# A change to a kernel

A Trainium2 kernel in Tile. Each change is traced through the code before it is run; then its result is given, and at the end why.

## The inputs

From the reference program:

~~~python
D_MODEL = 1024
BATCH = 1
SEQ = 256
DEPTH = 1
N_MIXERS = 2
D_FF = 4 * D_MODEL
EPS = 1e-6
GLA_HEADS = 4
GLA_DK = D_MODEL // 2
GLA_DV = D_MODEL
GLA_HEAD_K = GLA_DK // GLA_HEADS
GLA_HEAD_V = GLA_DV // GLA_HEADS
GLA_GATE_RANK = 16
GLA_GATE_NORM = 16.0
GLA_CHUNK = 64
GLA_IN = 2 * GLA_DK + 2 * GLA_DV + GLA_GATE_RANK
FOX_HEADS = 16
FOX_HEAD_DIM = D_MODEL // FOX_HEADS
FOX_BLOCK = 128
FOX_IN = 3 * D_MODEL + FOX_HEADS + D_MODEL
DEPTH_2 = 2
GRID_W = 64
CTX_LEN = 256
N_MIXERS_2 = 4
HEAD_DIM = 64
ROPE_THETA = 10000.0
NA_HEADS = 16
NA_WIN_H = 8
NA_WIN_W = 16
GQA_HEADS = 16
GQA_KV_HEADS = 4
SWA_HEADS = 16
SWA_KV_HEADS = 2
SWA_WINDOW = 128
Q_BLOCK = 128
LRU_WIDTH = D_MODEL
LRU_BLOCKS = 16
LRU_BLOCK_DIM = LRU_WIDTH // LRU_BLOCKS
CONV_WIDTH = 4
LRU_C = 8.0
FFN_HIDDEN = ((8 * D_MODEL + 2) // 3 + 255) // 256 * 256
N_MOD = 6
MASK_VALUE = -1e30
N_NA_LAYERS = (DEPTH_2 + 3) // N_MIXERS_2
N_GQA_LAYERS = (DEPTH_2 + 2) // N_MIXERS_2
def setup_inputs(seed=0):
    out = dict(first_inputs(seed))
    for name, value in second_inputs(seed + 1).items():
        if name != "x":
            out[name + "_2"] = value
    return out
def setup_inputs(seed=0):
    import zlib
    import numpy as np
    out = dict(_drawn_inputs(seed))
    spreads = {}
    factors = {'norm_mix_2': 8.0,
     'norm_ffn_2': 6.633,
     'norm_final_2': 2.713,
     'na_rpb_2': 8.0,
     'gqa_q_gain_2': 8.0,
     'gqa_k_gain_2': 8.0}
    for name, (base, spread) in spreads.items():
        noise = np.random.default_rng([zlib.crc32(name.encode()), seed]).standard_normal(out[name].shape)
        drawn = base * np.exp(spread * noise) if base else spread * noise
        out[name] = __import__('jax').numpy.asarray(drawn.astype(out[name].dtype))
    for name, factor in factors.items():
        out[name] = (out[name] * factor).astype(out[name].dtype)
    return out
~~~

## The kernel

This version passes the check below.

~~~python
from contextlib import ExitStack
import numpy as np
import concourse.bass as bass
import concourse.tile as tile
from concourse import mybir
from concourse._compat import with_exitstack
F32 = mybir.dt.float32
F32R = mybir.dt.float32r
U8 = mybir.dt.uint8
AF = mybir.ActivationFunctionType
ALU = mybir.AluOpType
AX = mybir.AxisListType
P = 128
D = 1024
KD = D // P
S = 256
NT = S // P
EPS = 1e-6
NEG = -3.0e38
LEVELS = (1, 2, 4, 8, 16, 32, 64)
C_IDENT, C_TRI, C_NAM, C_COS, C_SIN, C_END = 0, 128, 256, 320, 448, 576
(V_MIX0, V_FFN0, V_MIXA, V_MIXB, V_FFNA, V_FFNB, V_C, V_CC) = range(8)
@with_exitstack
def net(ctx, tc, x, vecs, w_in, gk_up, g_onorm, w_out, ff1, ff2, final_norm, ctx_in,
        ada_w, ada_b, norm_final, ffn_in, ffn_out, na_qkv, na_rpb, na_o,
        gqa_qkv, q_gain, k_gain, gqa_o, cmat, cmask, out):
    nc = tc.nc
    V, A, G, T = nc.vector, nc.scalar, nc.gpsimd, nc.tensor
    sb = ctx.enter_context(tc.tile_pool(name="sb", bufs=1))
    ps = ctx.enter_context(tc.tile_pool(name="ps", bufs=1, space=bass.MemoryType.PSUM))
    ctr = [0]
    def nm(s):
        ctr[0] += 1
        return f"{s}_{ctr[0]}"
    def g4(shape, dt=F32):
        return sb.tile([P] + shape, dt, tag="g", bufs=NG, name=nm("g"))
    def g2(shape, dt=F32):
        return sb.tile([P] + shape, dt, tag="t", bufs=NT2, name=nm("t"))
    def col(n=8):
        return sb.tile([P, n], F32, tag="c", bufs=40, name=nm("c"))
    def acc(dt=F32):
        return ps.tile([P, 512], dt, tag="acc", bufs=4, name=nm("acc"))
    def mmt(dt=F32):
        return ps.tile([P, 512], dt, tag="mm", bufs=4, name=nm("mm"))
    NG, NT2 = 26, 14
    def const(shape, name, dt=F32):
        return sb.tile(shape, dt, name=name)
    cm = const([P, C_END], "cm")
    nc.sync.dma_start(out=cm, in_=cmat)
    ident = cm[:, C_IDENT:C_IDENT + P]
    tri = cm[:, C_TRI:C_TRI + P]
    xin = []
    for t in range(NT):
        xt = g4([D])
        nc.sync.dma_start(out=xt, in_=x[t * P:(t + 1) * P, :])
        xin.append(xt)
    vc = const([P, 8, KD], "vc")
    nc.sync.dma_start(out=vc, in_=vecs)
    masks = const([P, len(LEVELS), P], "masks", U8)
    mask_f = g4([len(LEVELS), P])
    nc.sync.dma_start(out=mask_f, in_=cmask)
    G.tensor_copy(out=masks, in_=mask_f)
    gkup = const([17, 512], "gkup")
    nc.sync.dma_start(out=gkup, in_=gk_up)
    identr = const([P, P], "identr", F32R)
    V.tensor_copy(out=identr, in_=ident)
    onesr = const([P, P], "onesr", F32R)
    ones_f = g2([P])
    V.memset(ones_f, 1.0)
    V.tensor_copy(out=onesr, in_=ones_f)
    def bcast_row(dst, src, n):
        nc.sync.dma_start(out=dst, in_=bass.AP(tensor=src.tensor, offset=src.offset, ap=[[0, P], [1, n]]))
    def fetch(parts):
        raw = sb.tile([P, 2048], F32, tag="raw", bufs=3, name=nm("raw"))
        o = 0
        for ap in parts:
            a, b = ap.shape[1], ap.shape[2]
            nc.sync.dma_start(out=raw[:, o:o + a * b].rearrange("p (a b) -> p a b", b=b), in_=ap)
            o += a * b
        return raw
    def split(raw, lo, n):
        h = sb.tile([P, n], F32R, tag="wh", bufs=4, name=nm("wh"))
        l = sb.tile([P, n], F32R, tag="wl", bufs=4, name=nm("wl"))
        A.copy(out=h, in_=raw[:, lo:lo + n])
        V.tensor_tensor(out=l, in0=raw[:, lo:lo + n], in1=h, op=ALU.subtract)
        return h, l
    def stream(parts):
        raw = fetch(parts)
        return [split(raw, 0, 1024), split(raw, 1024, 1024)]
    def krows(w, k0, nk, c0, ncol):
        return w[k0 * P:(k0 + nk) * P, c0:c0 + ncol].rearrange("(k p) n -> p k n", p=P)
    def mm3(o, lh, ll, rh, rl, first, last):
        T.matmul(o, lhsT=lh, rhs=rh, start=first, stop=False)
        T.matmul(o, lhsT=ll, rhs=rh, start=False, stop=False)
        T.matmul(o, lhsT=lh, rhs=rl, start=False, stop=last)
    mhalf = const([P, 8], "mhalf")
    G.memset(mhalf, -0.5)
    def inv_root(o, ms, n):
        G.tensor_scalar(out=ms, in0=ms, scalar1=EPS, scalar2=None, op0=ALU.add)
        G.tensor_tensor(out=o, in0=ms, in1=mhalf[:, 0:n], op=ALU.pow)
    def rstd_of(src):
        junk = g4([D])
        ms = col()
        A.activation(out=junk, in_=src, func=AF.Square, scale=1.0 / 32.0, accum_out=ms[:, 0:1])
        r = col()
        inv_root(r[:, 0:1], ms[:, 0:1], 1)
        return r[:, 0:1], junk
    def normed(src):
        r, xn = rstd_of(src)
        V.tensor_scalar(out=xn, in0=src, scalar1=r, scalar2=None, op0=ALU.mult)
        return xn
    def to_T(xns, dst, t0, scale, bias):
        n = P * len(xns)
        for k in range(KD):
            pt = mmt()
            for i, xn in enumerate(xns):
                T.transpose(out=pt[:, i * P:(i + 1) * P], in_=xn[:, k * P:(k + 1) * P], identity=ident)
            h, l = dst[k][:, 0, t0:t0 + n], dst[k][:, 1, t0:t0 + n]
            if bias is None:
                A.activation(out=h, in_=pt[:, :n], func=AF.Copy, scale=scale[:, k:k + 1])
                V.scalar_tensor_tensor(out=l, in0=pt[:, :n], scalar=scale[:, k:k + 1], in1=h,
                                       op0=ALU.mult, op1=ALU.subtract)
            else:
                r = g2([n])
                V.tensor_scalar(out=r, in0=pt[:, :n], scalar1=scale[:, k:k + 1], scalar2=bias[:, k:k + 1],
                                op0=ALU.mult, op1=ALU.add)
                A.copy(out=h, in_=r)
                V.tensor_tensor(out=l, in0=r, in1=h, op=ALU.subtract)
    def new_T(n):
        return [g4([2, n], F32R) for _ in range(KD)]
    scol = const([P, 2, KD], "scol")
    A.activation(out=scol, in_=vc[:, V_C:V_CC + 1, :], func=AF.Silu)
    modc = {}
    gates = {}
    def ada_chunk(L, j, both):
        v, half = j // 2, j % 2
        n_c = 2 if both else 1
        accs = [g2([512]) for _ in range(n_c)]
        for hf in range(2):
            raw = sb.tile([P, 4, 512], F32, tag="raw", bufs=3, name=nm("ada"))
            nc.sync.dma_start(out=raw, in_=krows(ada_w[L], 4 * hf, 4, 512 * j, 512))
            for ci in range(n_c):
                for kk in range(4):
                    k = 4 * hf + kk
                    if k == 0:
                        V.tensor_scalar(out=accs[ci], in0=raw[:, kk, :], scalar1=scol[:, ci, k:k + 1],
                                        scalar2=None, op0=ALU.mult)
                    else:
                        V.scalar_tensor_tensor(out=accs[ci], in0=raw[:, kk, :], scalar=scol[:, ci, k:k + 1],
                                               in1=accs[ci], op0=ALU.mult, op1=ALU.add)
            yield
        brow = sb.tile([1, 512], F32, tag="brow", bufs=1, name=nm("brow"))
        nc.sync.dma_start(out=brow, in_=ada_b[L:L + 1, 512 * j:512 * (j + 1)])
        for ci in range(n_c):
            a = accs[ci]
            G.tensor_tensor(out=a[0:1, :], in0=a[0:1, :], in1=brow, op=ALU.add)
            ah = g2([512], F32R)
            al = g2([512], F32R)
            A.copy(out=ah, in_=a)
            V.tensor_tensor(out=al, in0=a, in1=ah, op=ALU.subtract)
            pb = mmt()
            T.matmul(pb, lhsT=onesr, rhs=ah, start=True, stop=False)
            T.matmul(pb, lhsT=onesr, rhs=al, start=False, stop=True)
            if v in (2, 5):
                if half == 0:
                    gates[(L, ci, v)] = g4([D])
                A.copy(out=gates[(L, ci, v)][:, half * 512:(half + 1) * 512], in_=pb)
            else:
                if half == 0:
                    modc[(L, ci, v)] = const([P, KD], nm("mod"))
                row = g2([512])
                A.copy(out=row[0:1, :], in_=pb[0:1, :])
                with nc.allow_non_contiguous_dma(reason="column layout"):
                    for k in range(4):
                        nc.sync.dma_start(out=modc[(L, ci, v)][:, half * 4 + k:half * 4 + k + 1],
                                          in_=row[0:1, k * P:(k + 1) * P])
            if half == 1 and v in (1, 4):
                g = {(0, 1): V_MIXA, (1, 1): V_MIXB, (0, 4): V_FFNA, (1, 4): V_FFNB}[(L, v)]
                m = modc[(L, ci, v)]
                V.scalar_tensor_tensor(out=m, in0=m, scalar=1.0, in1=vc[:, g, :], op0=ALU.add, op1=ALU.mult)
        yield
    def ada_jobs(jobs):
        for L, j, both in jobs:
            yield from ada_chunk(L, j, both)
    def run(gen, n=1):
        for _ in range(n):
            next(gen, None)
    adaA = ada_jobs([(0, j, True) for j in range(4)])
    adaB = ada_jobs([(0, j, True) for j in range(4, 10)])
    adaC = ada_jobs([(0, j, True) for j in (10, 11)] + [(1, j, True) for j in range(4)]
                    + [(1, j, False) for j in range(4, 12)])
    xT = new_T(S)
    to_T([normed(t) for t in xin], xT, 0, vc[:, V_MIX0, :], None)
    def xs(T_, k, t0, n):
        return T_[k][:, 0, t0:t0 + n], T_[k][:, 1, t0:t0 + n]
    gkraw = g2([KD, 16])
    nc.sync.dma_start(out=gkraw, in_=krows(w_in, 0, KD, 3072, 16))
    gkh, gkl = g2([KD, 16], F32R), g2([KD, 16], F32R)
    A.copy(out=gkh, in_=gkraw)
    V.tensor_tensor(out=gkl, in0=gkraw, in1=gkh, op=ALU.subtract)
    pg = mmt()
    for k in range(KD):
        mm3(pg[0:16, :S], gkh[:, k, :], gkl[:, k, :], *xs(xT, k, 0, S), k == 0, k == KD - 1)
    gkT = const([32, S], "gkT")
    V.memset(gkT, 1.0)
    A.copy(out=gkT[0:16, :], in_=pg[0:16, :S])
    qT, kT = g4([4, S]), g4([4, S])
    for c in range(4):
        us = stream([krows(w_in, 0, KD, 256 * c, 256)])
        for f in range(2):
            pq = mmt()
            for k in range(KD):
                h, l = us[k // 4]
                o = (k % 4) * 256 + f * P
                mm3(pq[:, :S], h[:, o:o + P], l[:, o:o + P], *xs(xT, k, 0, S), k == 0, k == KD - 1)
            fi = 2 * c + f
            if fi < 4:
                A.mul(out=qT[:, fi, :], in_=pq[:, :S], mul=float(P) ** -0.5)
            else:
                A.copy(out=kT[:, fi - 4, :], in_=pq[:, :S])
    bT = g4([4, S])
    for t in range(NT):
        pz = mmt()
        T.matmul(pz, lhsT=gkT[0:17, t * P:(t + 1) * P], rhs=gkup, start=True, stop=True)
        e = g2([512])
        A.activation(out=e, in_=pz, func=AF.Abs)
        A.activation(out=e, in_=e, func=AF.Exp, scale=-1.0)
        A.activation(out=e, in_=e, func=AF.Ln, bias=1.0)
        la = g2([512])
        V.scalar_tensor_tensor(out=la, in0=pz, scalar=0.0, in1=e, op0=ALU.min, op1=ALU.subtract)
        pb = mmt()
        for h in range(4):
            T.matmul(pb[:, h * P:(h + 1) * P], lhsT=la[:, h * P:(h + 1) * P], rhs=tri, start=True, stop=True)
        A.copy(out=bT[:, :, t * P:(t + 1) * P], in_=pb.rearrange("p (h t) -> p h t", h=4))
    AT = [g2([4, P]) for _ in range(NT)]
    ATc = g2([4, P])
    def level_diag():
        for t in range(NT):
            pd = mmt()
            sl = slice(t * P, (t + 1) * P)
            for h in range(4):
                T.matmul(pd[:, h * P:(h + 1) * P], lhsT=kT[:, h, sl], rhs=qT[:, h, sl], start=True, stop=True)
            V.tensor_tensor(out=AT[t], in0=pd.rearrange("p (h t) -> p h t", h=4),
                            in1=ident.rearrange("p (o t) -> p o t", o=1).to_broadcast([P, 4, P]), op=ALU.mult)
    def level(li):
        s = LEVELS[li]
        nb = 4 * S // (2 * s)
        e = g4([nb, 2 * s])
        b = bT.rearrange("p h t -> p (h t)").rearrange("p (n w) -> p n w", w=2 * s)
        qv = qT.rearrange("p h t -> p (h t)").rearrange("p (n w) -> p n w", w=2 * s)
        kv = kT.rearrange("p h t -> p (h t)").rearrange("p (n w) -> p n w", w=2 * s)
        ref = b[:, :, s - 1:s].to_broadcast([P, nb, s])
        V.tensor_tensor(out=e[:, :, 0:s], in0=ref, in1=b[:, :, 0:s], op=ALU.subtract)
        V.tensor_tensor(out=e[:, :, s:2 * s], in0=b[:, :, s:2 * s], in1=ref, op=ALU.subtract)
        ef = e.rearrange("p n w -> p (n w)")
        A.activation(out=ef, in_=ef, func=AF.Exp)
        V.tensor_tensor(out=e[:, :, 0:s], in0=e[:, :, 0:s], in1=kv[:, :, 0:s], op=ALU.mult)
        V.tensor_tensor(out=e[:, :, s:2 * s], in0=e[:, :, s:2 * s], in1=qv[:, :, s:2 * s], op=ALU.mult)
        for t in range(NT):
            pl = mmt()
            for h in range(4):
                X = ef[:, h * S + t * P:h * S + (t + 1) * P]
                T.matmul(pl[:, h * P:(h + 1) * P], lhsT=X, rhs=X, start=True, stop=True)
            V.copy_predicated(out=AT[t], mask=masks[:, li:li + 1, :].to_broadcast([P, 4, P]),
                              data=pl.rearrange("p (h t) -> p h t", h=4))
    def level_cross():
        e = g4([4, S])
        V.tensor_tensor(out=e[:, :, 0:P], in0=bT[:, :, 0:P], in1=bT[:, :, P - 1:P].to_broadcast([P, 4, P]),
                        op=ALU.subtract)
        A.activation(out=e[:, :, 0:P], in_=e[:, :, 0:P], func=AF.Exp, scale=-1.0)
        A.activation(out=e[:, :, P:S], in_=bT[:, :, P:S], func=AF.Exp)
        V.tensor_tensor(out=e[:, :, 0:P], in0=e[:, :, 0:P], in1=kT[:, :, 0:P], op=ALU.mult)
        V.tensor_tensor(out=e[:, :, P:S], in0=e[:, :, P:S], in1=qT[:, :, P:S], op=ALU.mult)
        pl = mmt()
        for h in range(4):
            T.matmul(pl[:, h * P:(h + 1) * P], lhsT=e[:, h, 0:P], rhs=e[:, h, P:S], start=True, stop=True)
        A.copy(out=ATc, in_=pl.rearrange("p (h t) -> p h t", h=4))
    core = [level_diag] + [lambda li=li: level(li) for li in range(len(LEVELS))] + [level_cross]
    vtok, sg = [], []
    gon = const([P, 256], "gon")
    bcast_row(gon, g_onorm, 256)
    for part in range(2):
        ac = [[acc() for _ in range(2)] for _ in range(NT)]
        for kc in range(4):
            us = stream([krows(w_in, 2 * kc, 2, 1024 + 1024 * part, 1024)])
            for kk in range(2):
                k = 2 * kc + kk
                h, l = us[kk]
                for t in range(NT):
                    xh, xl = xs(xT, k, t * P, P)
                    for hf in range(2):
                        mm3(ac[t][hf], xh, xl, h[:, hf * 512:(hf + 1) * 512], l[:, hf * 512:(hf + 1) * 512],
                            k == 0, k == KD - 1)
            if core:
                core.pop(0)()
        for t in range(NT):
            d = g4([D])
            for hf in range(2):
                o = d[:, hf * 512:(hf + 1) * 512]
                if part == 0:
                    A.copy(out=o, in_=ac[t][hf])
                else:
                    A.activation(out=o, in_=ac[t][hf], func=AF.Silu)
            if part == 1:
                V.tensor_tensor(out=d.rearrange("p (h v) -> p h v", h=4), in0=d.rearrange("p (h v) -> p h v", h=4),
                                in1=gon.rearrange("p (o v) -> p o v", o=1).to_broadcast([P, 4, 256]), op=ALU.mult)
            (vtok if part == 0 else sg).append(d)
    while core:
        core.pop(0)()
    yT = new_T(S)
    ys = []
    for t in range(NT):
        po = [mmt(), mmt()]
        ms, rs = col(), col()
        y = g4([D])
        for h in range(4):
            o = po[h // 2][:, (h % 2) * 256:(h % 2) * 256 + 256]
            vs = slice(h * 256, (h + 1) * 256)
            T.matmul(o, lhsT=AT[t][:, h, :], rhs=vtok[t][:, vs], start=True, stop=(t == 0))
            if t == 1:
                T.matmul(o, lhsT=ATc[:, h, :], rhs=vtok[0][:, vs], start=False, stop=True)
        for h in range(4):
            o = po[h // 2][:, (h % 2) * 256:(h % 2) * 256 + 256]
            A.activation(out=y[:, h * 256:(h + 1) * 256], in_=o, func=AF.Square, scale=1.0 / 16.0,
                         accum_out=ms[:, h:h + 1])
        inv_root(rs[:, 0:4], ms[:, 0:4], 4)
        for h in range(4):
            o = po[h // 2][:, (h % 2) * 256:(h % 2) * 256 + 256]
            vs = slice(h * 256, (h + 1) * 256)
            V.scalar_tensor_tensor(out=y[:, vs], in0=o, scalar=rs[:, h:h + 1], in1=sg[t][:, vs],
                                   op0=ALU.mult, op1=ALU.mult)
        ys.append(y)
    def plain_T(ys, dst):
        n = P * len(ys)
        for k in range(KD):
            pt = mmt()
            for i, y in enumerate(ys):
                T.transpose(out=pt[:, i * P:(i + 1) * P], in_=y[:, k * P:(k + 1) * P], identity=ident)
            A.copy(out=dst[k][:, 0, :n], in_=pt[:, :n])
            V.tensor_tensor(out=dst[k][:, 1, :n], in0=pt[:, :n], in1=dst[k][:, 0, :n], op=ALU.subtract)
    plain_T(ys, yT)
    def out_proj(w, src, n_t):
        ac = [[acc() for _ in range(2)] for _ in range(n_t)]
        for kc in range(4):
            us = stream([krows(w, 2 * kc, 2, 0, 1024)])
            for kk in range(2):
                k = 2 * kc + kk
                h, l = us[kk]
                for t in range(n_t):
                    xh, xl = xs(src, k, t * P, P)
                    for hf in range(2):
                        mm3(ac[t][hf], xh, xl, h[:, hf * 512:(hf + 1) * 512], l[:, hf * 512:(hf + 1) * 512],
                            k == 0, k == KD - 1)
        return ac
    def residual(res, ac):
        for hf in range(2):
            o = res[:, hf * 512:(hf + 1) * 512]
            V.tensor_tensor(out=o, in0=ac[hf], in1=o, op=ALU.add)
    ac = out_proj(w_out, yT, NT)
    for t in range(NT):
        residual(xin[t], ac[t])
    hT = new_T(S)
    to_T([normed(t) for t in xin], hT, 0, vc[:, V_FFN0, :], None)
    ac = [[acc() for _ in range(2)] for _ in range(NT)]
    NF = 4096 // P
    w2 = None
    pend = None
    def ff1_down(u, f, w):
        h, l = w
        for t in range(NT):
            uh, ul = u[:, 0, t * P:(t + 1) * P], u[:, 1, t * P:(t + 1) * P]
            for hf in range(2):
                mm3(ac[t][hf], uh, ul, h[:, hf * 512:(hf + 1) * 512], l[:, hf * 512:(hf + 1) * 512],
                    f == 0, f == NF - 1)
    for c in range(NF // 2):
        us = stream([krows(ff1, 0, KD, 256 * c, 256)])
        w2 = stream([krows(ff2, 2 * c, 2, 0, 1024)])
        for f in range(2):
            pu = mmt()
            for k in range(KD):
                h, l = us[k // 4]
                o = (k % 4) * 256 + f * P
                mm3(pu[:, :S], h[:, o:o + P], l[:, o:o + P], *xs(hT, k, 0, S), k == 0, k == KD - 1)
            r = g2([S])
            A.activation(out=r, in_=pu[:, :S], func=AF.Relu)
            V.tensor_tensor(out=r, in0=r, in1=r, op=ALU.mult)
            u = g2([2, S], F32R)
            A.copy(out=u[:, 0, :], in_=r)
            V.tensor_tensor(out=u[:, 1, :], in0=r, in1=u[:, 0, :], op=ALU.subtract)
            if pend is not None:
                ff1_down(*pend)
            pend = (u, 2 * c + f, w2[f])
        run(adaA)
    ff1_down(*pend)
    run(adaA, 100)
    fnb = g4([D])
    bcast_row(fnb, final_norm, D)
    lat = []
    for t in range(NT):
        residual(xin[t], ac[t])
        r, _ = rstd_of(xin[t])
        V.scalar_tensor_tensor(out=xin[t], in0=xin[t], scalar=r, in1=fnb, op0=ALU.mult, op1=ALU.mult)
        lat.append(xin[t])
    N2 = 2 * S
    aT = new_T(N2)
    def ctx_tiles():
        ts_ = []
        for t in range(NT):
            c = g4([D])
            nc.sync.dma_start(out=c, in_=ctx_in[t * P:(t + 1) * P, :])
            ts_.append(c)
        return ts_
    to_T([normed(t) for t in ctx_tiles()], aT, S, modc[(0, 1, 1)], modc[(0, 1, 0)])
    to_T([normed(t) for t in lat], aT, 0, modc[(0, 0, 1)], modc[(0, 0, 0)])
    vna = [g4([D]) for _ in range(4)]
    for hf in range(2):
        ac = [acc() for _ in range(4)]
        for kc in range(2):
            us = stream([krows(na_qkv, 4 * kc, 4, 2048 + 512 * hf, 512)])
            for kk in range(4):
                k = 4 * kc + kk
                h, l = us[kk // 2]
                o = (kk % 2) * 512
                for t in (2, 3, 0, 1):
                    xh, xl = xs(aT, k, t * P, P)
                    mm3(ac[t], xh, xl, h[:, o:o + 512], l[:, o:o + 512], k == 0, k == KD - 1)
        for t in range(4):
            A.copy(out=vna[t][:, hf * 512:(hf + 1) * 512], in_=ac[t])
    rpb = na_rpb
    nam = cm[:, C_NAM:C_NAM + 64].rearrange("p (o c) -> p o c", o=1)
    oraw = [None] * KD
    def na_proj(pr):
        us = stream([krows(na_qkv, 0, KD, P * pr, P), krows(na_qkv, 0, KD, D + P * pr, P)])
        pq, pk = acc(), acc()
        for o, (h, l) in ((pq, us[0]), (pk, us[1])):
            for k in range(KD):
                mm3(o, h[:, k * P:(k + 1) * P], l[:, k * P:(k + 1) * P], *xs(aT, k, 0, N2), k == 0, k == KD - 1)
        qs = g4([2, N2], F32R)
        kh = g4([2, N2], F32R)
        kl = g4([2, N2], F32R)
        for e in range(2):
            a, b = slice(e * 64, e * 64 + 64), slice(64 - e * 64, 128 - e * 64)
            A.mul(out=qs[a, e, 0:S], in_=pq[a, 0:S][:, ::-1], mul=0.125)
            A.mul(out=qs[a, e, S:N2], in_=pq[a, S:N2], mul=0.125)
            V.scalar_tensor_tensor(out=qs[b, e, 0:S], in0=pq[a, 0:S][:, ::-1], scalar=0.125, in1=qs[a, e, 0:S],
                                   op0=ALU.mult, op1=ALU.subtract)
            V.scalar_tensor_tensor(out=qs[b, e, S:N2], in0=pq[a, S:N2], scalar=0.125, in1=qs[a, e, S:N2],
                                   op0=ALU.mult, op1=ALU.subtract)
            A.copy(out=kh[a, e, :], in_=pk[a, :])
            V.tensor_tensor(out=kl[a, e, :], in0=pk[a, :], in1=kh[a, e, :], op=ALU.subtract)
            A.copy(out=kh[b, e, :], in_=kh[a, e, :])
            A.copy(out=kl[b, e, :], in_=kl[a, e, :])
        return qs, kh, kl
    def softmax_tail(p, l, pieces):
        rl = col()
        V.reciprocal(out=rl[:, 0:1], in_=l)
        V.tensor_scalar(out=p, in0=p, scalar1=rl[:, 0:1], scalar2=None, op0=ALU.mult)
    def na_attn(pr, qs, kh, kl):
        pts = []
        for e in range(2):
            head = 2 * pr + e
            bm = g2([NT, 4, 64])
            for t in range(NT):
                for r in range(2):
                    src = bass.AP(tensor=rpb.tensor, offset=rpb.offset + head * 465 + (2 * t + r + 4) * 31 - 48,
                                  ap=[[1, 64], [31, 4], [1, 64]])
                    nc.sync.dma_start(out=bm[r * 64:(r + 1) * 64, t, :, :], in_=src)
                V.tensor_tensor(out=bm[:, t, :, :], in0=bm[:, t, :, :], in1=nam.to_broadcast([P, 4, 64]), op=ALU.add)
            ptl = g4([4, S])
            ptx = g2([2, S])
            sc = mmt()
            for t in range(NT):
                q = qs[:, e, S + t * P:S + (t + 1) * P]
                o = sc[:, t * S:(t + 1) * S]
                T.matmul(o, lhsT=q, rhs=kh[:, e, S:N2], start=True, stop=False)
                T.matmul(o, lhsT=q, rhs=kl[:, e, S:N2], start=False, stop=True)
            pc = g2([NT, S])
            mx, ls = col(), col()
            V.tensor_reduce(out=mx[:, 0:2], in_=sc.rearrange("p (t s) -> p t s", t=2), axis=AX.X, op=ALU.max,
                            negate=True)
            for t in range(NT):
                A.activation(out=pc[:, t, :], in_=sc[:, t * S:(t + 1) * S], func=AF.Exp, bias=mx[:, t:t + 1],
                             accum_out=ls[:, t:t + 1])
            V.reciprocal(out=ls[:, 2:4], in_=ls[:, 0:2])
            ptc = mmt()
            for t in range(NT):
                V.tensor_scalar(out=pc[:, t, :], in0=pc[:, t, :], scalar1=ls[:, 2 + t:3 + t], scalar2=None,
                                op0=ALU.mult)
                for c in range(2):
                    T.transpose(out=ptc[:, c * S + t * P:c * S + (t + 1) * P], in_=pc[:, t, c * P:(c + 1) * P],
                                identity=ident)
            A.copy(out=ptx, in_=ptc.rearrange("p (c q) -> p c q", c=2))
            for t in range(NT):
                sl = mmt()
                q = qs[:, e, t * P:(t + 1) * P]
                T.matmul(sl, lhsT=q, rhs=kh[:, e, :], start=True, stop=False)
                T.matmul(sl, lhsT=q, rhs=kl[:, e, :], start=False, stop=True)
                pl = g2([N2])
                mx, ls = col(), col()
                V.tensor_tensor_reduce(out=pl[:, 0:S], in0=bm[:, t, :, :].rearrange("p i c -> p (i c)"),
                                       in1=sl[:, 0:S], scale=1.0, scalar=NEG, op0=ALU.add, op1=ALU.max,
                                       accum_out=mx[:, 0:1])
                V.tensor_reduce(out=mx[:, 1:2], in_=sl[:, S:N2], axis=AX.X, op=ALU.max)
                V.tensor_reduce(out=mx[:, 2:3], in_=mx[:, 0:2], axis=AX.X, op=ALU.max, negate=True)
                A.activation(out=pl[:, 0:S], in_=pl[:, 0:S], func=AF.Exp, bias=mx[:, 2:3], accum_out=ls[:, 0:1])
                A.activation(out=pl[:, S:N2], in_=sl[:, S:N2], func=AF.Exp, bias=mx[:, 2:3],
                             accum_out=ls[:, 1:2])
                V.tensor_tensor(out=ls[:, 2:3], in0=ls[:, 0:1], in1=ls[:, 1:2], op=ALU.add)
                V.reciprocal(out=ls[:, 3:4], in_=ls[:, 2:3])
                V.tensor_scalar(out=pl, in0=pl, scalar1=ls[:, 3:4], scalar2=None, op0=ALU.mult)
                pt = mmt()
                for c in range(4):
                    T.transpose(out=pt[:, c * P:(c + 1) * P], in_=pl[:, c * P:(c + 1) * P], identity=ident)
                A.copy(out=ptl[:, :, (1 - t) * P:(2 - t) * P],
                       in_=pt.rearrange("p (c q) -> p c q", c=4)[:, :, ::-1])
            pts.append((ptl, ptx))
        po = acc()
        for c in range(4):
            for e in range(2):
                hs = slice((2 * pr + e) * 64, (2 * pr + e + 1) * 64)
                T.matmul(po[e * 64:(e + 1) * 64, 0:S], lhsT=vna[c][:, hs], rhs=pts[e][0][:, c, :],
                         start=(c == 0), stop=(c == 3))
        for c in range(2):
            for e in range(2):
                hs = slice((2 * pr + e) * 64, (2 * pr + e + 1) * 64)
                T.matmul(po[e * 64:(e + 1) * 64, S:N2], lhsT=vna[2 + c][:, hs], rhs=pts[e][1][:, c, :],
                         start=(c == 0), stop=(c == 1))
        oraw[pr] = g2([N2])
        A.copy(out=oraw[pr], in_=po)
    prev = na_proj(0)
    for pr in range(KD):
        na_attn(pr, *prev)
        prev = na_proj(pr + 1) if pr + 1 < KD else None
        run(adaB, 3)
    run(adaB, 100)
    def gated(res, acs, gate, hf):
        o = slice(hf * 512, (hf + 1) * 512)
        tmp = g2([512])
        V.tensor_tensor(out=tmp, in0=acs, in1=gate[:, o], op=ALU.mult)
        V.tensor_tensor(out=res[:, o], in0=tmp, in1=res[:, o], op=ALU.add)
    hc = ctx_tiles()
    oT = new_T(N2)
    for k in range(KD):
        A.copy(out=oT[k][:, 0, :], in_=oraw[k])
        V.tensor_tensor(out=oT[k][:, 1, :], in0=oraw[k], in1=oT[k][:, 0, :], op=ALU.subtract)
    resid = [lat[0], lat[1], hc[0], hc[1]]
    for hf in range(2):
        ac = [acc() for _ in range(4)]
        for kc in range(2):
            us = stream([krows(na_o, 4 * kc, 4, 512 * hf, 512)])
            for kk in range(4):
                k = 4 * kc + kk
                h, l = us[kk // 2]
                o = (kk % 2) * 512
                for t in range(4):
                    xh, xl = xs(oT, k, t * P, P)
                    mm3(ac[t], xh, xl, h[:, o:o + 512], l[:, o:o + 512], k == 0, k == KD - 1)
        for t in range(4):
            gated(resid[t], ac[t], gates[(0, t // 2, 2)], hf)
    FH = 2816
    NFT = FH // P
    def ffn_up(L, f, src, n):
        us = stream([krows(ffn_in[L], 0, KD, P * f, P), krows(ffn_in[L], 0, KD, FH + P * f, P)])
        pa, pg_ = mmt(), mmt()
        for o, (h, l) in ((pa, us[0]), (pg_, us[1])):
            for k in range(KD):
                mm3(o[:, :n], h[:, k * P:(k + 1) * P], l[:, k * P:(k + 1) * P], *xs(src, k, 0, n),
                    k == 0, k == KD - 1)
        a = g2([n])
        A.activation(out=a, in_=pa[:, :n], func=AF.Silu)
        V.tensor_tensor(out=a, in0=pg_[:, :n], in1=a, op=ALU.mult)
        u = g4([2, n], F32R) if n > S else g2([2, n], F32R)
        A.copy(out=u[:, 0, :], in_=a)
        V.tensor_tensor(out=u[:, 1, :], in0=a, in1=u[:, 0, :], op=ALU.subtract)
        return u
    fT = new_T(N2)
    to_T([normed(t) for t in lat], fT, 0, modc[(0, 0, 4)], modc[(0, 0, 3)])
    to_T([normed(t) for t in hc], fT, S, modc[(0, 1, 4)], modc[(0, 1, 3)])
    HALF = NFT // 2
    for part in range(2):
        uu = []
        for f in range(HALF):
            uu.append(ffn_up(0, part * HALF + f, fT, N2))
            run(adaC, 2)
        if part == 1:
            run(adaC, 100)
        for hf in range(2):
            ac = [acc() for _ in range(4)]
            for kc in range(3):
                nk = min(4, HALF - 4 * kc)
                raw = fetch([krows(ffn_out[0], part * HALF + 4 * kc, nk, 512 * hf, 512)])
                for k2 in range(0, nk, 2):
                    m = min(2, nk - k2)
                    h, l = split(raw, k2 * 512, m * 512)
                    for kk in range(m):
                        f = 4 * kc + k2 + kk
                        o = kk * 512
                        for t in range(4):
                            xh, xl = uu[f][:, 0, t * P:(t + 1) * P], uu[f][:, 1, t * P:(t + 1) * P]
                            mm3(ac[t], xh, xl, h[:, o:o + 512], l[:, o:o + 512], f == 0, f == HALF - 1)
            for t in range(4):
                gated(resid[t], ac[t], gates[(0, t // 2, 5)], hf)
    bT2 = new_T(N2)
    to_T([normed(t) for t in hc], bT2, S, modc[(1, 1, 1)], modc[(1, 1, 0)])
    to_T([normed(t) for t in lat], bT2, 0, modc[(1, 0, 1)], modc[(1, 0, 0)])
    gq, gkk = const([P, 64], "gq"), const([P, 64], "gkk")
    bcast_row(gq, q_gain, 64)
    bcast_row(gkk, k_gain, 64)
    tabs = {}
    for name, g in (("q", gq), ("k", gkk)):
        for t in range(NT):
            cg, sg_ = const([P, 64], f"cg{name}{t}"), const([P, 64], f"sg{name}{t}")
            cos = cm[:, C_COS + 64 * t:C_COS + 64 * t + 64]
            sin = cm[:, C_SIN + 64 * t:C_SIN + 64 * t + 64]
            V.tensor_tensor(out=cg, in0=cos, in1=g, op=ALU.mult)
            sv, gv, dv = [z.rearrange("p (a b c) -> p a b c", a=2, b=2) for z in (sin, g, sg_)]
            for b in range(2):
                V.tensor_tensor(out=dv[:, :, b, :], in0=sv[:, :, b, :], in1=gv[:, :, 1 - b, :], op=ALU.mult)
            tabs[(name, t)] = (cg, sg_)
    def head_norm(src, nh):
        n = nh * 64
        sq = g2([nh, 64])
        A.activation(out=sq, in_=src.rearrange("p (h d) -> p h d", d=64), func=AF.Square, scale=0.125)
        ms, rs = col(), col()
        V.tensor_reduce(out=ms[:, :nh], in_=sq, axis=AX.X, op=ALU.add)
        inv_root(rs[:, :nh], ms[:, :nh], nh)
        V.tensor_tensor(out=sq, in0=src.rearrange("p (h d) -> p h d", d=64),
                        in1=rs[:, :nh].rearrange("p (h o) -> p h o", o=1).to_broadcast([P, nh, 64]), op=ALU.mult)
        return sq
    def bc_h(tab, nh):
        return tab.rearrange("p (o d) -> p o d", o=1).to_broadcast([P, nh, 64])
    def roped(y, nh, tab):
        cg, sg_ = tab
        a = g2([nh, 64])
        b = g2([nh, 64])
        V.tensor_tensor(out=a, in0=y, in1=bc_h(cg, nh), op=ALU.mult)
        yv = y.rearrange("p h (a b c) -> p h a b c", a=2, b=2)
        bv = b.rearrange("p h (a b c) -> p h a b c", a=2, b=2)
        sv = sg_.rearrange("p (a b c) -> p a b c", a=2, b=2)
        for aa in range(2):
            for bb in range(2):
                V.tensor_tensor(out=bv[:, :, aa, bb, :], in0=yv[:, :, aa, 1 - bb, :],
                                in1=sv[:, aa:aa + 1, bb, :].to_broadcast([P, nh, 16]), op=ALU.mult)
        V.tensor_tensor(out=a, in0=a, in1=b, op=ALU.add)
        return a
    kH, kL = g4([2, N2], F32R), g4([2, N2], F32R)
    kH2, kL2 = g4([2, N2], F32R), g4([2, N2], F32R)
    kHs = [kH[:, 0, :], kH[:, 1, :], kH2[:, 0, :], kH2[:, 1, :]]
    kLs = [kL[:, 0, :], kL[:, 1, :], kL2[:, 0, :], kL2[:, 1, :]]
    vg = [None] * 4
    ac = [acc() for _ in range(4)]
    for kc in range(2):
        us = stream([krows(gqa_qkv, 4 * kc, 4, D, 512)])
        for kk in range(4):
            k = 4 * kc + kk
            h, l = us[kk // 2]
            o = (kk % 2) * 512
            for t in (2, 3, 0, 1):
                xh, xl = xs(bT2, k, t * P, P)
                mm3(ac[t], xh, xl, h[:, o:o + 512], l[:, o:o + 512], k == 0, k == KD - 1)
    for t in (2, 3, 0, 1):
        y = head_norm(ac[t][:, 0:256], 4)
        vg[t] = g2([256])
        A.copy(out=vg[t], in_=ac[t][:, 256:512])
        if t >= 2:
            z = g2([4, 64])
            V.tensor_tensor(out=z, in0=y, in1=bc_h(gkk, 4), op=ALU.mult)
            y = z
        else:
            y = roped(y, 4, tabs[("k", t)])
        kd, ke = g2([4, 2, 64], F32R), g2([4, 2, 64], F32R)
        for u in range(2):
            A.copy(out=kd[:, :, u, :], in_=y)
        V.tensor_tensor(out=ke[:, :, 0, :], in0=y, in1=kd[:, :, 0, :], op=ALU.subtract)
        A.copy(out=ke[:, :, 1, :], in_=ke[:, :, 0, :])
        pos = ((t + 2) % 4) * P
        for src, dst in ((kd, (kH, kH2)), (ke, (kL, kL2))):
            pt = mmt(F32R)
            for h in range(4):
                T.transpose(out=pt[:, h * P:(h + 1) * P], in_=src[:, h, :, :].rearrange("p u d -> p (u d)"),
                            identity=identr)
            for j in range(2):
                A.copy(out=dst[j][:, :, pos:pos + P],
                       in_=pt[:, j * S:(j + 1) * S].rearrange("p (h t) -> p h t", h=2))
    vorder = [vg[2], vg[3], vg[0], vg[1]]
    og = new_T(S)
    def q_half(hf):
        ac = [acc() for _ in range(2)]
        for kc in range(2):
            us = stream([krows(gqa_qkv, 4 * kc, 4, 512 * hf, 512)])
            for kk in range(4):
                k = 4 * kc + kk
                h, l = us[kk // 2]
                o = (kk % 2) * 512
                for t in range(2):
                    xh, xl = xs(bT2, k, t * P, P)
                    mm3(ac[t], xh, xl, h[:, o:o + 512], l[:, o:o + 512], k == 0, k == KD - 1)
        qst = [[None] * 2 for _ in range(2)]
        for t in range(2):
            y = roped(head_norm(ac[t], 8), 8, tabs[("q", t)])
            qd = g4([8, 2, 64], F32R)
            A.copy(out=qd[:, :, 0, :], in_=y)
            V.tensor_tensor(out=qd[:, :, 1, :], in0=y, in1=qd[:, :, 0, :], op=ALU.subtract)
            for j in range(2):
                pt = mmt(F32R)
                for h in range(4):
                    T.transpose(out=pt[:, h * P:(h + 1) * P],
                                in_=qd[:, 4 * j + h, :, :].rearrange("p u d -> p (u d)"), identity=identr)
                qst[j][t] = g2([4, P], F32R)
                A.copy(out=qst[j][t], in_=pt.rearrange("p (h t) -> p h t", h=4))
        return qst
    def gqa_pair(hp, qst):
        pts = []
        for e in range(2):
            head = 2 * hp + e
            kvh = head // 4
            j, hh = (head % 8) // 4, head % 4
            ptl = g4([4, S])
            for t in range(NT):
                sl = mmt()
                q = qst[j][t][:, hh, :]
                T.matmul(sl, lhsT=q, rhs=kHs[kvh], start=True, stop=False)
                T.matmul(sl, lhsT=q, rhs=kLs[kvh], start=False, stop=True)
                mx = col()
                pl = g2([N2])
                V.tensor_reduce(out=mx[:, 0:1], in_=sl, axis=AX.X, op=ALU.max)
                V.tensor_scalar(out=mx[:, 1:2], in0=mx[:, 0:1], scalar1=-0.125, scalar2=None, op0=ALU.mult)
                A.activation(out=pl, in_=sl, func=AF.Exp, bias=mx[:, 1:2], scale=0.125, accum_out=mx[:, 2:3])
                V.reciprocal(out=mx[:, 3:4], in_=mx[:, 2:3])
                V.tensor_scalar(out=pl, in0=pl, scalar1=mx[:, 3:4], scalar2=None, op0=ALU.mult)
                pt = mmt()
                for c in range(4):
                    T.transpose(out=pt[:, c * P:(c + 1) * P], in_=pl[:, c * P:(c + 1) * P], identity=ident)
                A.copy(out=ptl[:, :, t * P:(t + 1) * P], in_=pt.rearrange("p (c q) -> p c q", c=4))
            pts.append(ptl)
        po = acc()
        kvh = hp // 2
        for c in range(4):
            for e in range(2):
                T.matmul(po[e * 64:(e + 1) * 64, 0:S], lhsT=vorder[c][:, kvh * 64:(kvh + 1) * 64],
                         rhs=pts[e][:, c, :], start=(c == 0), stop=(c == 3))
        A.copy(out=og[hp][:, 0, :], in_=po[:, 0:S])
        V.tensor_tensor(out=og[hp][:, 1, :], in0=po[:, 0:S], in1=og[hp][:, 0, :], op=ALU.subtract)
    qa = q_half(0)
    for hp in range(4):
        if hp == 1:
            qb = q_half(1)
        gqa_pair(hp, qa)
    for hp in range(4, 8):
        gqa_pair(hp, qb)
    ac = out_proj(gqa_o, og, NT)
    for t in range(NT):
        for hf in range(2):
            gated(lat[t], ac[t][hf], gates[(1, 0, 2)], hf)
    nfb = g4([D])
    bcast_row(nfb, norm_final, D)
    eT = new_T(S)
    to_T([normed(t) for t in lat], eT, 0, modc[(1, 0, 4)], modc[(1, 0, 3)])
    ac = [[acc() for _ in range(2)] for _ in range(NT)]
    def ffn_down(u, f, w):
        h, l = w
        for t in range(NT):
            uh, ul = u[:, 0, t * P:(t + 1) * P], u[:, 1, t * P:(t + 1) * P]
            for hf in range(2):
                mm3(ac[t][hf], uh, ul, h[:, hf * 512:(hf + 1) * 512], l[:, hf * 512:(hf + 1) * 512],
                    f == 0, f == NFT - 1)
    pend = None
    for f in range(NFT):
        u = ffn_up(1, f, eT, S)
        if f % 2 == 0:
            w2 = stream([krows(ffn_out[1], f, 2, 0, 1024)])
        if pend is not None:
            ffn_down(*pend)
        pend = (u, f, w2[f % 2])
    ffn_down(*pend)
    for t in range(NT):
        for hf in range(2):
            gated(lat[t], ac[t][hf], gates[(1, 0, 5)], hf)
        r, y = rstd_of(lat[t])
        V.scalar_tensor_tensor(out=y, in0=lat[t], scalar=r, in1=nfb, op0=ALU.mult, op1=ALU.mult)
        nc.sync.dma_start(out=out[t * P:(t + 1) * P, :], in_=y)
def _constants():
    cm = np.zeros((P, C_END), np.float32)
    cm[:, C_IDENT:C_IDENT + P] = np.eye(P, dtype=np.float32)
    j, i = np.meshgrid(np.arange(P), np.arange(P), indexing="ij")
    cm[:, C_TRI:C_TRI + P] = np.where(j <= i, np.float32(1.0 / 16.0), np.float32(0.0))
    qc = 63 - (np.arange(P) % 64)
    kc = np.arange(64)
    start = np.clip(qc - 8, 0, 48)
    inside = (kc[None, :] >= start[:, None]) & (kc[None, :] < start[:, None] + 16)
    cm[:, C_NAM:C_NAM + 64] = np.where(inside, np.float32(0.0), np.float32(-1e30))
    inv = (np.float32(1.0) / (np.float32(10000.0) ** (np.arange(0, 32, 2, dtype=np.float32) / np.float32(32)))).astype(np.float32)
    tok = np.arange(S)
    for t in range(NT):
        tt = tok[t * P:(t + 1) * P]
        for a, pos in enumerate((tt // 64, tt % 64)):
            ang = (pos.astype(np.float32)[:, None] * inv).astype(np.float32)
            c, s = np.cos(ang), np.sin(ang)
            o = C_COS + 64 * t + 32 * a
            cm[:, o:o + 16] = c
            cm[:, o + 16:o + 32] = c
            o = C_SIN + 64 * t + 32 * a
            cm[:, o:o + 16] = -s
            cm[:, o + 16:o + 32] = s
    mk = np.zeros((P, len(LEVELS), P), np.float32)
    for n, s in enumerate(LEVELS):
        mk[:, n, :] = (j // (2 * s) == i // (2 * s)) & (j % (2 * s) < s) & (i % (2 * s) >= s)
    return cm, mk
def kernel(**inputs):
    import concourse.bacc as _bacc
    from concourse.bass_utils import run_bass_kernel_spmd as _run
    f = {k: np.asarray(v) for k, v in inputs.items()}
    def cols(v):
        return v.reshape(KD, P).T
    vecs = np.stack([cols(f["l0_norm_mix"]), cols(f["l0_norm_ffn"]), cols(f["norm_mix_2"][0]),
                     cols(f["norm_mix_2"][1]), cols(f["norm_ffn_2"][0]), cols(f["norm_ffn_2"][1]),
                     cols(f["c_2"][0]), cols(f["c_ctx_2"])], axis=1)
    cm, mk = _constants()
    ins = [
        ("x", f["x"][0]), ("vecs", vecs), ("w_in", f["l0_w_in"]),
        ("gk_up", np.concatenate([f["l0_w_gk_up"], f["l0_b_gk"][None]], axis=0)),
        ("g_onorm", f["l0_g_onorm"]), ("w_out", f["l0_w_out"]), ("ff1", f["l0_w_ff1"]), ("ff2", f["l0_w_ff2"]),
        ("final_norm", f["final_norm"]), ("ctx", f["ctx_2"][0]), ("ada_w", f["ada_w_2"]), ("ada_b", f["ada_b_2"]),
        ("norm_final", f["norm_final_2"]), ("ffn_in", f["ffn_w_in_2"]), ("ffn_out", f["ffn_w_out_2"]),
        ("na_qkv", f["na_w_qkv_2"][0]), ("na_rpb", f["na_rpb_2"][0].reshape(-1)), ("na_o", f["na_w_o_2"][0]),
        ("gqa_qkv", f["gqa_w_qkv_2"][0]), ("q_gain", f["gqa_q_gain_2"][0]), ("k_gain", f["gqa_k_gain_2"][0]),
        ("gqa_o", f["gqa_w_o_2"][0]), ("cmat", cm), ("cmask", mk),
    ]
    nc = _bacc.Bacc("TRN2", target_bir_lowering=False, num_devices=1)
    arrays, args = {}, []
    for name, a in ins:
        a = np.ascontiguousarray(a)
        arrays[f"in_{name}_dram"] = a
        args.append(nc.dram_tensor(f"in_{name}_dram", a.shape, mybir.dt.from_np(a.dtype), kind="ExternalInput").ap())
    args.append(nc.dram_tensor("out_0_dram", (S, D), F32, kind="ExternalOutput").ap())
    with tile.TileContext(nc) as tc:
        net(tc, *args)
    r = _run(nc, [arrays], core_ids=[0])
    return r.results[0]["out_0_dram"].reshape(1, S, D)
~~~

## The check

Each version is built for the chip and then run in the instruction-level simulator with its race detector on. The run must end, and the outputs must be finite and agree with the reference within bounds. A version can fail by a data race, a semaphore race, a deadlock, NaN or inf, wrong values, a read of memory that it has not written, or a refusal by the build. The simulator fills memory that was never written with NaN and refuses most reads of bytes that still belong to an earlier tile. Tile gives a tile its slot at its first write; tiles of one tag take their slots in the order in which the code first writes them, while other ready work may be reordered; a deadlock over slots is found when the kernel is built. The race detector takes semaphore waits and drains, with what follows from them, as order. Queue order serves between TensorE's matmuls and transposes, except in the row-tile case below; on another engine it does not order a compute instruction's write after an earlier compute instruction's read, whatever the distance. It also counts as data races, when nothing orders them, two engines on one PSUM bank and 32-partition quadrant, reads included; two matmuls from different row tiles of one tiling mode into one bank and quadrant; and two Pool instructions in which different Q7 cores both read or both write the same 16 partitions, the cores being counted from each operand's start partition. A wait on an engine's compute instruction covers its earlier compute instructions. Most reads of SBUF or PSUM bytes last written under another tensor's name are refused, padding included.

## Change 1, to the kernel above

~~~diff
--- before.py
+++ after.py
@@ -833,7 +833,7 @@
         arrays[f"in_{name}_dram"] = a
         args.append(nc.dram_tensor(f"in_{name}_dram", a.shape, mybir.dt.from_np(a.dtype), kind="ExternalInput").ap())
     args.append(nc.dram_tensor("out_0_dram", (S, D), F32, kind="ExternalOutput").ap())
-    with tile.TileContext(nc) as tc:
+    with tile.TileContext(nc, linearize=True) as tc:
         net(tc, *args)
     r = _run(nc, [arrays], core_ids=[0])
     return r.results[0]["out_0_dram"].reshape(1, S, D)
~~~

### Trace

1. The diff has one hunk, in `kernel`. `tile.TileContext(nc)` becomes `tile.TileContext(nc, linearize=True)`. No instruction, operand, tag, `bufs` count, shape or DRAM index changes. The setting can touch only the order in which the traced instructions are issued, and so every tag with limited slots: `g` 26, `t` 14, `wh`/`wl` 4 each, `raw` 3, `acc` 4, `mm` 4, `c` 40, `brow` 1.

2. The meaning of the argument is not printed, and the Trainium skill does not say. The plain reading is that instructions go out in traced order, none overtaking an earlier one. Extra ordering adds no race. It can hurt in one place: an instruction waiting for a slot whose release depends on a later traced instruction. Without linearization other ready work may pass the blocked writer. The question is therefore whether traced order ever needs more live tiles than `bufs`.

3. PSUM first. `acc`: in the GLA part loop, `ac` holds four tiles, all read by `A.copy` or `A.activation` before the next part's first matmul. `out_proj` then takes four, drained by `residual` before the ff1 accumulators are first written. `mm` holds at most two or three together (`po`, `pt`). Four banks each suffice in traced order.

4. Weights up to the FFN. In the projections, `us = stream(...)` writes two `wh` and two `wl` tiles, and all their matmuls are traced before the next `stream`. Live count is 2 of 4. `raw`: `fetch` writes one tile and `split` reads it straight away. No block.

5. ff1 loop, c=0. `us = stream([krows(ff1, ...)])` writes `wh` tiles A0, A1. `w2 = stream([krows(ff2, ...)])` writes B0, B1. All four slots are full. At f=0, `pu` reads A0, A1; `pend` is None, then `pend = (u, 0, w2[0])`. At f=1, `pu` reads A0, A1 for the last time, and `ff1_down(*pend)` reads B0 for the last time. Then `pend = (u, 1, w2[1])`. B1 has not been read by any traced matmul.

6. c=1. A0, A1 and B0 can release, so three slots are free. `us` takes two for A0', A1'. The ff2 `stream` calls `split(raw, 0, 1024)`, whose `A.copy(out=h, ...)` takes the third for B0'. Then `split(raw, 1024, 1024)` runs `A.copy(out=h, ...)` for B1' and needs a fifth live tile: B1, A0', A1', B0', B1' against `bufs=4`. `wl` counts the same way.

7. Who frees a slot? B1's last readers are the matmuls of `ff1_down(*pend)`, traced at c=1, f=0, after that iteration's `pu`, Relu and `u` writes. A0' and A1' are last read by `pu` at f=1, and B0' by `ff1_down` at f=1. Every release lies after the blocked `A.copy`. In the free schedule, `pu` from A0', A1' and then `ff1_down` on B1 are ready and may pass the blocked copy, so B1 releases. In traced order nothing may pass, so the wait is circular. Middle trips (c=7) and the last (c=15) repeat the same count.

8. Could another line release B1 earlier? `run(adaA)` at the end of c=0 reads `raw`, `accs` and `scol`, not `w2`. The `ff1_down(*pend)` after the loop serves only c=15. Nothing closes it.

9. Remaining places. The last FFN also delays by one, but `ffn_up` reads its two `us` tiles fully before the new `w2` stream, giving previous w2[1] plus two new, or at odd f two `us` plus two: at most 4. Layer-0 FFN, tag `g`: part 0 at f=10 has 11 u, 8 `fT`, 4 residuals, 3 gates = 26, and part 1 at f=9 has 10+8+4+4 = 26. At part 1, f=10, the matmuls that last read `fT` precede the write of u, so `fT` can free first. Attention, tag `t`: at pr=7, 7 `oraw`, a `bm`, two `ptx`, `pc` and `pl` stay below 14. Only ff1 overcommits.

10. Weighing: no data or semaphore race is added, and no values change. The one fault is the slot cycle at ff1, c=1, certain if linearizing means traced order, and a slot deadlock is found when the kernel is built. The residual doubt is whether the option instead serializes an order already scheduled, in which case the version would run. Forecast: the build finds a deadlock over the `wh`/`wl` slots.

Verdict before the run: it deadlocks (chance of passing: 14 in 100).

### Result

The version deadlocked.

~~~text
DeadlockException: Deadlock detected!
Tile wh_253_1331 (needed by I-1333, InstTensorCopy from kernel.py::84) is waiting for a slot of tag 'wh' of pool 'sb' (bufs=4); all of that tag's slots are held by wh_234_1225, wh_246_1317, wh_248_1321, wh_251_1327.
If the tiles on a line above must be live at the same time, raise bufs= for their tag or give some of them another tag.
  line 836, in kernel: with tile.TileContext(nc, linearize=True) as tc:
~~~

## Trying a fix

Steps 5 to 7 found this fault. The waiting wh_253_1331 is B1' of c=1. The holders are wh_234_1225 (B1), wh_246_1317 (A0'), wh_248_1321 (A1') and wh_251_1327 (B0'). B1 must meet its last `ff1_down` before the new ff2 pair is written.

~~~diff
--- before.py
+++ after.py
@@ -375,5 +375,4 @@
     for c in range(NF // 2):
         us = stream([krows(ff1, 0, KD, 256 * c, 256)])
-        w2 = stream([krows(ff2, 2 * c, 2, 0, 1024)])
         for f in range(2):
             pu = mmt()
@@ -390,4 +389,6 @@
             if pend is not None:
                 ff1_down(*pend)
+            if f == 0:
+                w2 = stream([krows(ff2, 2 * c, 2, 0, 1024)])
             pend = (u, 2 * c + f, w2[f])
         run(adaA)
~~~

At f=0 `ff1_down` now reads B1 before the ff2 `stream`, so `wh` and `wl` peak at A0', A1', B0', B1', four of four. No tile is added, so space is unchanged. Recounts in traced order give `g` at most 26 and `t` at most 13 of 14. The remaining risk is a hidden fault later on, chiefly where `g` is exactly full, or in how linearization orders the rest. Chance of passing: 87 in 100.

The patched version passed the check.

The run confirms the cure: with the ff2 `stream` traced after `ff1_down`, the build gets past the old cycle, meets no other and the check passes, though the patched version was not run on a chip. `linearize=True` stays. Given up is the traced lead of the ff2 fetch and splits over the f=0 matmuls. Keeping `fetch` early and moving only the two `split` calls would serve too, but was not run.

## Why change 1 failed

The rule is that a first write waits when no slot of its tag is free, and the wait can end only if a holder's last accesses, reads or writes, can still finish. It comes from the message's slot wait, read against the traced order. Before the change the same loop was protected because later ready work could be reordered: `pu`, then `ff1_down`, could pass the blocked copy. With `linearize=True` they apparently cannot.

On a chip. The build stops while the instructions are being ordered, so no program exists and nothing reaches a chip.

The trace in hindsight. The forecast of a deadlock was right, and steps 5 to 7 decided it. Step 9's sums recount: 11+8+4+3 and 10+8+4+4 are both 26. Step 2 rested on a guess, since the meaning of `linearize` is not printed. The result settles the doubt of step 10: the option does constrain slot allocation. "Only ff1 overcommits" was not shown by the first build, which stopped at the first cycle. The patched version bears it out: only the ff1 loop was mended, and the whole kernel then built and passed in linearized order.

To carry over. When a change forces Tile to keep traced order, count per tag the tiles live at each first write. Include tiles carried over by a delayed consumer such as `pend`, and check that a release is traced before the write that needs the slot.
